# A change to a kernel

A Trainium2 kernel in Tile. Each change is traced through the code before it is run; then its result is given, and at the end why.

## The inputs

From the reference program:

~~~python
D_MODEL = 1024
BATCH = 1
SEQ = 512
DEPTH = 2
DEC_BATCH = 1
DEC_SEQ = 64
PAST_LEN = 1024
CHUNK = 64
POOL_WIDTH = 512
POOL_GROUPS = 4
POOL_GROUP_WIDTH = POOL_WIDTH // POOL_GROUPS
POOL_WINDOWS = (2, 4, 8, 16)
POOL_STATE = max(POOL_WINDOWS) - 1
N_HEADS = 8
HEAD_DIM = 64
ATTN_WIDTH = N_HEADS * HEAD_DIM
IDX_HEADS = 8
IDX_DIM = 32
TOPK_MAX = 256
QUERY_BLOCK = 128
ROPE_THETA = 10000.0
EPS = 1e-6
IN_SIZES = (POOL_WIDTH, POOL_WIDTH, ATTN_WIDTH, ATTN_WIDTH, ATTN_WIDTH,
            IDX_HEADS * IDX_DIM, IDX_DIM, IDX_HEADS, ATTN_WIDTH, D_MODEL, D_MODEL)
IN_COLS = sum(IN_SIZES)
kernel_name = 'streaming_pool_dsa_hybrid_step'
_drawn_inputs = setup_inputs
def setup_inputs(seed: int = 0) -> dict:
    key = jax.random.key(seed)
    ks = jax.random.split(key, 16)
    f32 = jnp.float32
    return {
        'x_prompt': jax.random.normal(ks[0], (BATCH, SEQ, D_MODEL), f32),
        'x_sample': jax.random.normal(ks[1], (DEC_BATCH, DEC_SEQ, D_MODEL), f32),
        'cache_k': jax.random.normal(ks[2], (DEPTH, DEC_BATCH, PAST_LEN, N_HEADS, HEAD_DIM), f32),
        'cache_v': jax.random.normal(ks[3], (DEPTH, DEC_BATCH, PAST_LEN, N_HEADS, HEAD_DIM), f32),
        'cache_kidx': jax.random.normal(ks[4], (DEPTH, DEC_BATCH, PAST_LEN, IDX_DIM), f32),
        'state_pool': jax.random.normal(ks[5], (DEPTH, DEC_BATCH, POOL_STATE, POOL_WIDTH), f32),
        'norm_g': 1.0 + 0.02 * jax.random.normal(ks[6], (DEPTH, D_MODEL), f32),
        'w_in': jax.random.normal(ks[7], (DEPTH, D_MODEL, IN_COLS), f32) * D_MODEL ** -0.5,
        'w_pool_mix': jax.random.normal(ks[8], (DEPTH, POOL_GROUPS, POOL_GROUP_WIDTH, POOL_GROUP_WIDTH), f32) * POOL_GROUP_WIDTH ** -0.5,
        'pool_scale': 1.0 + 0.02 * jax.random.normal(ks[9], (DEPTH, POOL_WIDTH), f32),
        'w_pool_out': jax.random.normal(ks[10], (DEPTH, POOL_WIDTH, D_MODEL), f32) * POOL_WIDTH ** -0.5,
        'w_attn_out': jax.random.normal(ks[11], (DEPTH, ATTN_WIDTH, D_MODEL), f32) * ATTN_WIDTH ** -0.5,
        'w_o': jax.random.normal(ks[12], (DEPTH, D_MODEL, D_MODEL), f32) * D_MODEL ** -0.5,
        'final_norm_g': 1.0 + 0.02 * jax.random.normal(ks[13], (D_MODEL,), f32),
    }
def setup_inputs(seed=0):
    import zlib
    import numpy as np
    out = dict(_drawn_inputs(seed))
    spreads = {}
    factors = {'pool_scale': 6.945,
     'final_norm_g': 7.502,
     'cache_k': 3.334,
     'cache_v': 2.703,
     'cache_kidx': 3.03}
    for name, (base, spread) in spreads.items():
        noise = np.random.default_rng([zlib.crc32(name.encode()), seed]).standard_normal(out[name].shape)
        drawn = base * np.exp(spread * noise) if base else spread * noise
        out[name] = __import__('jax').numpy.asarray(drawn.astype(out[name].dtype))
    for name, factor in factors.items():
        out[name] = (out[name] * factor).astype(out[name].dtype)
    return out
~~~

## The kernel

This version passes the check below. Parts that the changes do not touch are left out, as marked.

~~~python
from contextlib import ExitStack
import numpy as np
import concourse.bass as bass
import concourse.tile as tile
from concourse import mybir
from concourse._compat import with_exitstack
from concourse.masks import make_identity
F32 = mybir.dt.float32
F32R = mybir.dt.float32r
AF = mybir.ActivationFunctionType
OP = mybir.AluOpType
P = 128
D = 1024
TP = 512
TS = 64
T = TP + TS
HT = T // 2
DEPTH = 2
PAST = 1024
NS = PAST + TS
NSH = NS // 2
NH = 8
HD = 64
ID = 32
WIN = (2, 4, 8, 16)
PST = 15
EPS = 1e-6
KP = 128
KS_SEL = 256
NEG_OUT = -3.0e38
NEG_SEL = -3.4e38
NEG_CUT = -3.2e38
NEG_MASK = -1.0e30
SHUF = list(range(16, 32)) + list(range(16))
PTW = 13 * P
NPROB = 8
NTMP = 8
NQ = 18
ROOM = 1.0
EPS_T = 0.15
MARGIN = 0.7
UNITS = 4
ORDER = [(n, i) for n in ("u", "z") for i in range(4)]
for _m in range(4):
    ORDER += [("gp", 2 * _m), ("gp", 2 * _m + 1), ("po", _m)]
for _m in range(4):
    ORDER += [("k", _m), ("q", _m), ("v", _m)]
ORDER += [("za", i) for i in range(4)] + [("ga", i) for i in range(8)]
class Plan:
    DVE_2X = ("tensor_scalar", "tensor_copy")
    def __init__(self):
        self.free = dict.fromkeys(("pe", "act", "dve", "pool", "dma"), 0.0)
        self.there = {}
        self.todo = []
        self.last = {}
        self.rings = {}
        self.func = None
    @property
    def now(self):
        return self.free["pe"]
    @staticmethod
    def span(ap):
        dims = ap.ap
        step, n = dims[0]
        p, lo = divmod(ap.offset, step) if step else (0, ap.offset)
        hi = lo
        for s, k in dims[1:]:
            if s < 0:
                lo += s * (k - 1)
            else:
                hi += s * (k - 1)
        return p, p + n, lo, hi + 1
    def ready(self, ap, eng=None):
        p0, p1, lo, hi = self.span(ap)
        return max((t + (0.0 if by == eng == "pe" else late) for a, b, c, d, t, by, late in self.there.get(ap.tensor.name, ())
                    if a < p1 and p0 < b and c < hi and lo < d), default=0.0)
    def wrote(self, ap, t, by=None, late=0.0):
        r = self.span(ap)
        had = self.there.setdefault(ap.tensor.name, [])
        had[:] = [x for x in had if not (r[0] <= x[0] and x[1] <= r[1] and r[2] <= x[2] and x[3] <= r[3])]
        had.append(r + (t, by, late))
    def cost(self, eng, op, out, ins, func):
        n = 1
        for k in out.shape[1:]:
            n *= k
        from_psum = any(x.space == bass.MemoryType.PSUM for x in ins)
        if eng == "pe":
            rows = max(n, 4 if op == "transpose" else 1)
            if op == "transpose":
                return 0.107 * n / P
            return max(n / 2400.0, 0.03) if ins[0].dtype == F32R else 4 * max(n, 64) / 2400.0
        if eng == "act":
            t = 0.07 + 0.84e-3 * n
            if func is not None and func not in (AF.Copy, AF.Square, AF.Relu) and func != self.func:
                self.func = func
                t += 1.3
            return t
        if eng == "dve":
            if op in ("max", "tensor_reduce"):
                n = 1
                for k in ins[0].shape[1:]:
                    n *= k
            return 0.08 + (0.53e-3 if op in self.DVE_2X and not from_psum else 1.04e-3) * n
        if eng == "pool":
            return 0.14 + (2.13e-3 if op == "tensor_tensor" else 0.75e-3) * n
        return 0.5
    def run(self, eng, op, args, kw):
        outs, ins = [], []
        named = dict(kw)
        pos = list(args)
        for key in ("out", "accum_out"):
            if named.get(key) is not None:
                outs.append(named.pop(key))
        if "out" not in kw and pos:
            outs.insert(0, pos.pop(0))
        func = None
        for x in pos + list(named.values()):
            if hasattr(x, "tensor"):
                ins.append(x)
            elif isinstance(x, AF):
                func = x
        start = max([self.free[eng]] + [self.ready(x, eng) for x in ins] + [self.ready(x, eng) for x in outs])
        end = start + self.cost(eng, op, outs[0], ins, func)
        self.free[eng] = end
        late = 0.12
        if eng == "dma":
            n = 1
            for k in outs[0].shape[1:]:
                n *= k
            late = 2.0 + 4 * outs[0].shape[0] * n / 180e3
        for x in outs:
            self.wrote(x, end, eng, late)
        for x in outs + ins:
            self.last[x.tensor.name] = end
    def slot(self, tag, n, tile_):
        ring = self.rings.setdefault(tag, [])
        if len(ring) == n:
            self.wrote(tile_, self.last.get(ring.pop(0), 0.0))
        ring.append(tile_.tensor.name)
        return tile_
    def need(self, eng, *aps, room=None):
        now, e = self.now, self.free[eng]
        if room is not None and e - now > room:
            return False
        t = max([self.ready(x, eng) for x in aps], default=0.0)
        return t <= (now - MARGIN if eng == "pe" else max(e, now) + EPS_T)
    def start(self, gen, rank=1):
        item = [rank, len(self.todo), gen, None]
        self.todo.append(item)
        self.todo.sort(key=lambda x: x[0])
        self.step(item)
        return item
    def step(self, item):
        try:
            item[3] = next(item[2])
        except StopIteration:
            if item in self.todo:
                self.todo.remove(item)
    def pump(self):
        on = True
        while on:
            on = False
            for item in list(self.todo):
                if item[3]():
                    self.step(item)
                    on = True
                    break
    def finish(self, *items):
        while any(x in self.todo for x in items):
            self.pump()
            if any(x in self.todo for x in items):
                self.free["pe"] += 0.1
class Engine:
    def __init__(self, plan, name, engine):
        self.plan, self.name, self.engine = plan, name, engine
    def __getattr__(self, op):
        f = getattr(self.engine, op)
        def call(*args, **kw):
            self.plan.run(self.name, op, args, kw)
            return f(*args, **kw)
        return call
@with_exitstack
def encoder_step(ctx: ExitStack, tc: tile.TileContext, a: dict):
    nc = tc.nc
    plan = Plan()
    pe, act, dve, pool, dma = (Engine(plan, n, e) for n, e in (
        ("pe", nc.tensor), ("act", nc.scalar), ("dve", nc.vector), ("pool", nc.gpsimd), ("dma", nc.sync)))
    need, start = plan.need, plan.start
    one = ctx.enter_context(tc.tile_pool(name="one", bufs=1))
    rot = ctx.enter_context(tc.tile_pool(name="rot", bufs=1))
    psum = ctx.enter_context(tc.tile_pool(name="psum", bufs=1, space=bass.MemoryType.PSUM))
    dram = ctx.enter_context(tc.tile_pool(name="dram", bufs=1, space=bass.MemoryType.DRAM))
    ctx.enter_context(tc.manual_schedule())
    def fix(name, shape, dtype=F32):
        return one.tile(shape, dtype, name=name)
    def tmp(n=T, dtype=F32):
        return rot.tile([P, 608], dtype, name="tmp", tag="tmp", bufs=NTMP)[:, :n]
    def quart(dtype=F32):
        return rot.tile([P, 2 * T], dtype, name="quart", tag="quart", bufs=NQ)
    def big(dtype=F32R):
        return rot.tile([P, 3584], dtype, name="big", tag="big", bufs=2)
    def prob():
        return rot.tile([P, 512], F32, name="prob", tag="prob", bufs=NPROB)
    def ps_mm():
        return plan.slot("mm", 2, psum.tile([P, 2, 512], F32, name="mm", tag="mm", bufs=2))
    def ps_s():
        return plan.slot("sm", 4, psum.tile([P, 512], F32, name="sm", tag="sm", bufs=4))
    def halves(x):
        return x.rearrange("p (a b) -> p a b", a=2)
    def when(cond, fn, rank=1):
        def go():
            yield cond
            fn()
        return start(go(), rank)
# ... lines 215 to 218 left out
    state = {"load": 0, "split": 0, "next": 0}
    def load_to(n):
        while state["load"] < min(n, len(pieces)):
            i = state["load"]
            l, j = pieces[i]
            raw_of[i] = rot.tile([P, 1024], F32, name="raw", tag="raw", bufs=3)
            dma.dma_start(raw_of[i], a["w"][l, j])
            state["load"] += 1
    def split_to(n):
        while state["split"] < min(n, len(pieces)):
            i = state["split"]
            load_to(i + 1)
            x = raw_of.pop(i)
            w = rot.tile([P, 2, 1024], F32R, name="whl", tag="whl", bufs=3)
            act.copy(w[:, 0], x)
            pool.tensor_tensor(w[:, 1], x, w[:, 0].bitcast(F32), op=OP.subtract)
            split_of[i] = w
            state["split"] += 1
    def weights():
        i = state["next"]
        state["next"] += 1
        split_to(i + 1)
        load_to(i + 4)
        w = split_of.pop(i)
        return w, i
    def split(h, lo, src, engine_l=None):
        act.copy(h, src)
        (engine_l or pool).tensor_tensor(lo, src, h.bitcast(F32), op=OP.subtract)
    ident = fix("ident", [P, P])
    make_identity(nc, ident)
    ones = fix("ones", [P, 1])
    dve.memset(ones, 1.0)
    scratch = fix("scratch", [P, 1])
    def preload(func):
        act.activation(scratch, ones, func)
    preload(AF.Sqrt)
    gains = fix("gains", [P, DEPTH + 1, 8])
    pscale = fix("pscale", [P, DEPTH, 4])
    icnt = fix("icnt", [P, 4, PST])
    spool = fix("spool", [P, DEPTH, 4, PST])
    def small_consts():
        dma.dma_start(pscale, a["pool_scale"])
        dma.dma_start(icnt, a["icnt"])
        dma.dma_start(spool, a["state"])
    mask0 = fix("mask0", [P, P])
    dve.memset(mask0, 0.0)
# ... lines 265 to 276 left out
    pool.memset(kiw.bitcast(F32), 0.0)
    Rt = fix("Rt", [P, T])
    Ct = fix("Ct", [P, T])
    St = fix("St", [P, T])
    rcol = fix("rcol", [P, 5, 4])
    wcol = fix("wcol", [P, 4, 8])
    tau = fix("tau", [P, 8])
    stat = fix("stat", [P, 2, 64])
    n_stat = [0]
    def stats():
        i = n_stat[0] % 16
        n_stat[0] += 1
        return stat[:, 0, 4 * i:4 * i + 4]
    qs_d = [[[dram.tile([P, T - P], F32, name=f"qs_{l}_{i}_{b}") for b in range(2)] for i in range(2)] for l in range(DEPTH)]
    x1 = [dram.tile([P, T], F32, name=f"x1_{m}") for m in range(8)]
    mp_d = [[dram.tile([P, T], F32, name=f"mp_{l}_{m}") for m in range(8)] for l in range(DEPTH)]
    def product(ps, w, xh, xl, nk, off=0):
        for k in range(nk):
            c = slice(off + k * P, off + (k + 1) * P)
            wh, wl = w[:, 0, c], w[:, 1, c]
            for s in range(2):
                cols = slice(s * HT, (s + 1) * HT)
                h, lo = xh[k // 2][:, (k % 2) * T:(k % 2 + 1) * T][:, cols], xl[k // 2][:, (k % 2) * T:(k % 2 + 1) * T][:, cols]
                o = ps[:, s, :HT]
                pe.matmul(o, lhsT=wh, rhs=h, start=k == 0, stop=False)
                pe.matmul(o, lhsT=wh, rhs=lo, start=False, stop=False)
                pe.matmul(o, lhsT=wl, rhs=h, start=False, stop=k == nk - 1)
            plan.pump()
    def block(xh, xl, nk=8):
        w, i = weights()
        split_to(i + 3)
        ps = ps_mm()
        product(ps, w, xh, xl, nk)
        return ps
    class Entry:
        def __init__(self, l):
            self.l = l
            self.h = [quart(F32R) for _ in range(4)] if l < DEPTH else None
            self.lo = [quart(F32R) for _ in range(4)] if l < DEPTH else None
            self.acc = rot.tile([P, T], F32, name="acc", tag="acc", bufs=1)
        def add(self, k, x):
            c = slice((k % 2) * T, (k % 2 + 1) * T)
            g = gains[:, self.l, k:k + 1]
            if self.h is not None:
                h = self.h[k // 2][:, c]
                act.activation(h, x, AF.Copy, scale=g)
                dve.scalar_tensor_tensor(self.lo[k // 2][:, c], x, g, h.bitcast(F32), op0=OP.mult, op1=OP.subtract)
            if k == 0:
                act.activation(self.acc, x, AF.Square)
            else:
                sq = tmp()
                act.activation(sq, x, AF.Square)
                (dve if k % 2 else pool).tensor_tensor(self.acc, sq, self.acc, op=OP.add)
        def added(self, k, x):
            c = slice((k % 2) * T, (k % 2 + 1) * T)
            g = gains[:, self.l, k:k + 1]
            yield lambda: need("act", x)
            if self.h is not None:
                h = self.h[k // 2][:, c]
                act.activation(h, x, AF.Copy, scale=g)
            sq = tmp() if k else self.acc
            act.activation(sq, x, AF.Square)
            if self.h is not None:
                yield lambda: need("dve", h)
                dve.scalar_tensor_tensor(self.lo[k // 2][:, c], x, g, h.bitcast(F32), op0=OP.mult, op1=OP.subtract)
            if k:
                eng = "dve" if k % 2 else "pool"
                yield lambda: need(eng, sq, self.acc)
                (dve if k % 2 else pool).tensor_tensor(self.acc, sq, self.acc, op=OP.add)
        def norm_a(self):
            ps = ps_s()
            for j in range(5):
                t0 = min(j * P, T - P)
                pe.matmul(ps[:, j:j + 1], lhsT=self.acc[:, t0:t0 + P], rhs=ones, start=True, stop=True)
            ms, r, u = rcol[:, :, 0], rcol[:, :, 1], rcol[:, :, 2]
            dve.tensor_scalar(ms, ps[:, 0:5], 1.0 / D, EPS, op0=OP.mult, op1=OP.add)
            act.activation(u, ms, AF.Sqrt)
            dve.reciprocal(r, u)
            dve.tensor_tensor(u, r, r, op=OP.mult)
            dve.tensor_tensor(u, u, ms, op=OP.mult)
            dve.tensor_scalar(u, u, -0.5, 1.5, op0=OP.mult, op1=OP.add)
            dve.tensor_tensor(r, r, u, op=OP.mult)
        def norm_b(self):
            ps, ps2 = ps_s(), ps_s()
            for j in range(5):
                pe.transpose((ps[:, j * P:(j + 1) * P] if j < 4 else ps2[:, :P]), rcol[:, j, 1:2].to_broadcast([P, P]), ident)
            act.copy(Rt[:, :TP], ps)
            dve.tensor_copy(Rt[:, TP:], ps2[:, P - TS:P])
    def prepare_ki(l):
        rk = rot.tile([P, 1024], F32, name="raw", tag="raw", bufs=3)
        rki = rk[:, :320].rearrange("p (k c) -> p k c", k=8)
        dma.dma_start(rk[:, :320], a["w_ki"][l])
        def ki_split():
            act.copy(kiw[:, :, 0:40], rki)
            pool.tensor_tensor(kiw[:, :, 64:104], rki, kiw[:, :, 0:40].bitcast(F32), op=OP.subtract)
        return ki_split
    def layer(l, x):
        xh, xl = x.h, x.lo
        def table(name):
            t = tmp()
            dma.dma_start(t, a["rope"][name])
            return t
        load_to(state["next"] + 2)
        ci_raw, si_raw = table(0), table(1)
        rc = quart()[:, :PAST]
        dma.dma_start(rc, a["c_kidx"][l])
        wm = quart()
        dma.dma_start(wm[:, :512], a["w_mix"][l])
        ps_k = ps_mm()
        for k in range(8):
            c = (k % 2) * T
            for s in range(2):
                cols = slice(c + s * HT, c + (s + 1) * HT)
                pe.matmul(ps_k[:, s, :HT], lhsT=kiw[:, k], rhs=xh[k // 2][:, cols], start=k == 0, stop=False)
                pe.matmul(ps_k[:, s, :HT], lhsT=kiw[:, k], rhs=xl[k // 2][:, cols], start=False, stop=k == 7)
        kt = tmp()
        act.copy(halves(kt[0:40]), ps_k[64:104, :, :HT])
        kr = tmp()
        dve.tensor_tensor(halves(kr[0:40]), ps_k[0:40, :, :HT], halves(kt[0:40]), op=OP.add)
        x.norm_a()
        ps_q0 = block(xh, xl)
        x.norm_b()
        CI, SI = tmp(), tmp()
        dve.tensor_tensor(CI, ci_raw, Rt, op=OP.mult)
        dve.tensor_tensor(SI, si_raw, Rt, op=OP.mult)
        QS = big()
        QSv = QS.rearrange("p (h t) -> p h t", h=8)
        done = set()
        def rope(ps, out, C, S):
            sh = tmp()
            dve.stream_shuffle(halves(sh), ps, SHUF)
            dve.tensor_tensor(halves(out), ps, halves(C), op=OP.mult)
            return sh
        def qi_out(b, ps):
            qr = tmp()
            sh = rope(ps[:, :, :HT], qr, CI, SI)
            h, lo = tmp(dtype=F32R), tmp(dtype=F32R)
            dve.tensor_tensor(sh, sh, SI, op=OP.mult)
            dve.tensor_tensor(qr, qr, sh, op=OP.add)
            def go():
                yield lambda: need("act", qr)
                act.copy(h, qr)
                yield lambda: need("dve", h)
                dve.tensor_tensor(lo, qr, h.bitcast(F32), op=OP.subtract)
                for i, s in enumerate((h, lo)):
                    yield lambda: need("dma", s)
                    dma.dma_start(qs_d[l][i][b], s[:, P:T].bitcast(F32))
                for i in range(4):
                    src = qs_d[l][i % 2][b]
                    yield lambda: need("dma", src)
                    dma.dma_start(QSv[32 * i:32 * i + 32, 4 * b:4 * b + 4, :].bitcast(F32),
                                  src.rearrange("(m r) t -> r m t", m=4))
                done.add(("qi", b))
            start(go(), 0)
        qi_out(0, ps_q0)
        ko = tmp()
        sh = tmp()
        KS = quart(F32R)[:, :T]
        dve.stream_shuffle(sh[0:32], kr[0:32], SHUF)
        dve.tensor_tensor(kr[32:40], kr[32:40], Rt[32:40], op=OP.mult)
        pool.tensor_tensor(sh[0:32], sh[0:32], SI[0:32], op=OP.mult)
        pool.tensor_tensor(ko[0:32], kr[0:32], CI[0:32], op=OP.mult)
        pool.tensor_tensor(ko[0:32], ko[0:32], sh[0:32], op=OP.add)
        KC = quart(F32R)[:, :PAST]
        wmx = quart(F32R)
        def ki_stack():
            yield lambda: need("act", ko[0:32])
            act.copy(KS[0:32], ko[0:32])
            act.copy(KS[32:64], ko[0:32])
            yield lambda: need("pool", KS[0:64])
            for r in (64, 96):
                pool.tensor_tensor(KS[r:r + 32], ko[0:32], KS[0:32].bitcast(F32), op=OP.subtract)
            dma.dma_start(a["o_kidx"][l], ko[0:32])
            yield lambda: need("pe", kr[32:40])
            ps = ps_s()
            for j in range(4):
                t0 = P * j if j else T - P
                pe.matmul(ps[:, 8 * j:8 * j + 8], lhsT=kr[32:40, t0:t0 + P], rhs=ident[32:40, 32:40], start=True, stop=True)
            dve.tensor_scalar(wcol[:, 1:4], ps[:, 8:32].rearrange("p (j h) -> p j h", j=3), 8 ** -0.5, None, op0=OP.mult)
            dve.tensor_scalar(wcol[0:64, 0, 0:4], ps[64:128, 0:8:2], 8 ** -0.5, None, op0=OP.mult)
            dve.tensor_scalar(wcol[64:128, 0, 0:4], ps[64:128, 1:8:2], 8 ** -0.5, None, op0=OP.mult)
            yield lambda: need("act", rc, room=1.0)
            act.copy(KC, rc)
            yield lambda: need("dve", KC, room=1.0)
            dve.tensor_tensor(KC[64:128], rc[64:128], KC[64:128].bitcast(F32), op=OP.subtract)
            done.add("ki")
            yield lambda: need("act", wm, room=1.0)
            act.copy(wmx[:, 0:512], wm[:, :512])
            yield lambda: need("pool", wmx, room=1.0)
            pool.tensor_tensor(wmx[:, 512:1024], wm[:, :512], wmx[:, 0:512].bitcast(F32), op=OP.subtract)
            done.add("wm")
        start(ki_stack(), 1)
        ps_q1 = block(xh, xl)
        qi_out(1, ps_q1)
        macc = quart()
        sacc = quart()
        smask = sacc
        def room(*aps):
            return lambda: need("dve", *aps, room=ROOM)
        def score_room(*aps):
            return lambda: need("pe", *aps) and need("dve", room=ROOM) and need("act", room=ROOM)
        def select():
            mv = {1: macc[:, 0:256], 2: macc[:, 256:640], 3: macc[:, 640:1152]}
# ... lines 480 to 483 left out
            for j in (1, 2, 3):
                n = P * (j + 1)
                acc = mv[j]
                for h in range(8):
                    yield score_room(QS, KS, wcol)
                    ps = ps_s()
                    pe.matmul(ps[:, :n], lhsT=QSv[:, h, (j - 1) * P:j * P], rhs=KS[:, :n], start=True, stop=True)
                    r = prob()
                    act.activation(r[:, :n], ps[:, :n], AF.Relu, scale=ID ** -0.5)
                    w = wcol[:, j, h:h + 1]
                    if h == 0:
                        dve.tensor_scalar(acc, r[:, :n], w, 0.0, op0=OP.mult, op1=OP.add)
                    else:
                        dve.scalar_tensor_tensor(acc, r[:, :n], w, acc, op0=OP.mult, op1=OP.add)
                dve.memset(acc[0:64, n - 64:n], NEG_OUT)
            yield from top((1, mv[1]), (2, mv[2]), (3, mv[3]))
            for hp in range(4):
                for c0, n in ((0, 512), (512, 512), (PAST, TS)):
                    yield score_room(QSs, KC)
                    ps = ps_s()
                    rhs = KC[:, c0:c0 + n] if c0 < PAST else KS[:, TP:]
                    pe.matmul(ps[:, :n], lhsT=QSs[:, hp * P:(hp + 1) * P], rhs=rhs, start=True, stop=True)
                    r = prob()
                    act.activation(r[:, :n], ps[:, :n], AF.Relu, scale=ID ** -0.5)
                    acc = sacc[:, c0:c0 + n]
                    w = wcol[:, 0, hp:hp + 1]
                    if hp == 0:
                        dve.tensor_scalar(acc, r[:, :n], w, 0.0, op0=OP.mult, op1=OP.add)
                    else:
                        dve.scalar_tensor_tensor(acc, r[:, :n], w, acc, op0=OP.mult, op1=OP.add)
            sw = quart()
            yield lambda: need("act", sacc, room=1.0)
# ... lines 516 to 576 left out
        pst = rot.tile([P, 4, 2, PST], F32, name="pst", tag="pst", bufs=1)
        pooled = {}
        def u_job(g):
# ... lines 580 to 586 left out
            W = 2 * PST + T
            n = W - PST
            def go():
                yield lambda: need("pool", ux)
                pool.tensor_copy(pst[:, g, 0], ux[:, TP:TP + PST])
                pool.tensor_copy(pst[:, g, 1], ux[:, W - PST:W])
                s, lo = ux, 0
                sums = [tmp(608) for _ in range(2 if g else 1)]
                for i in range(g + 1):
                    d = 1 << i
                    t = sums[i % 2]
                    yield room(s)
                    dve.tensor_tensor(t[:, lo + d:W], s[:, lo + d:W], s[:, lo:W - d], op=OP.add)
                    s, lo = t, lo + d
                pl = tmp(608)
                yield room()
                dve.scalar_tensor_tensor(pl[:, :n], s[:, PST:W], 1.0 / WIN[g], ux[:, PST:W], op0=OP.mult, op1=OP.subtract)
                dve.tensor_tensor(pl[:, 0:PST], s[:, PST:2 * PST], icnt[:, g], op=OP.mult)
                dve.tensor_tensor(pl[:, 0:PST], pl[:, 0:PST], ux[:, PST:2 * PST], op=OP.subtract)
                ph = quart(F32R)
                yield lambda: need("act", pl)
                act.copy(ph[:, :TP], pl[:, :TP])
                act.copy(ph[:, TP:T], pl[:, TP + PST:n])
                yield lambda: need("pool", ph[:, :T])
                pool.tensor_tensor(ph[:, T:T + TP], pl[:, :TP], ph[:, :TP].bitcast(F32), op=OP.subtract)
                pool.tensor_tensor(ph[:, T + TP:], pl[:, TP + PST:n], ph[:, TP:T].bitcast(F32), op=OP.subtract)
                pooled[g] = ph
                if len(pooled) == 4:
                    dma.dma_start(a["o_pool"][l], pst)
# ... lines 616 to 623 left out
            def go():
                sg = tmp()
                yield lambda: need("act", zt)
                act.activation(sg, zt, AF.Sigmoid)
                yield lambda: need("pool", sg)
                pool.tensor_tensor(sg, sg, zt, op=OP.mult)
                yield lambda: g in pooled and "wm" in done and need("pe", pooled[g], wmx) and need("dve", sg, room=ROOM)
                ph = pooled.pop(g)
                wh, wl = wmx[:, g * P:(g + 1) * P], wmx[:, 512 + g * P:512 + (g + 1) * P]
                av = tmp()
                for s in range(2):
                    ps = ps_s()
                    cols = slice(s * HT, (s + 1) * HT)
                    h, lo = ph[:, :T][:, cols], ph[:, T:][:, cols]
                    pe.matmul(ps[:, :HT], lhsT=wh, rhs=h, start=True, stop=False)
                    pe.matmul(ps[:, :HT], lhsT=wh, rhs=lo, start=False, stop=False)
                    pe.matmul(ps[:, :HT], lhsT=wl, rhs=h, start=False, stop=True)
                    dve.scalar_tensor_tensor(av[:, cols], ps[:, :HT], pscale[:, l, g:g + 1], sg[:, cols], op0=OP.mult, op1=OP.mult)
                c = slice((g % 2) * T, (g % 2 + 1) * T)
                yield lambda: need("act", av)
                act.copy(ah[g // 2][:, c], av)
                yield lambda: need("pool", ah[g // 2][:, c])
                pool.tensor_tensor(al[g // 2][:, c], av, ah[g // 2][:, c].bitcast(F32), op=OP.subtract)
# ... lines 647 to 652 left out
            def go():
                yield lambda: need("act", zt)
                act.activation(zt, zt, AF.Sigmoid)
# ... lines 656 to 658 left out
        def gp_job(m):
            sgs[m] = sigmoid_gate()
        def po_job(m2):
# ... lines 662 to 665 left out
            for i in range(2):
# ... lines 667 to 669 left out
                act.copy(halves(pb), ps[:, :, :HT])
                def go(pb=pb, sg=sgs.pop(2 * m2 + i), m=2 * m2 + i):
                    yield lambda: need("pool", pb, sg)
                    pool.tensor_tensor(pb, pb, sg, op=OP.mult)
                    yield lambda: need("dma", pb)
                    dma.dma_start(mp_d[l][m], pb)
                start(go(), 2)
        def head_tables():
            for raw, t in zip((table(2), table(3)), (Ct, St)):
                yield lambda: need("pool", raw)
                pool.tensor_tensor(t, raw, Rt, op=OP.mult)
# ... lines 681 to 688 left out
            def go():
                yield lambda: need("pool", sh)
                pool.tensor_tensor(sh, sh, St, op=OP.mult)
                pool.tensor_tensor(kr, kr, sh, op=OP.add)
                yield lambda: need("act", kr)
                for e in range(2):
                    r = slice(64 * e, 64 * e + 64)
                    act.copy(kq[r, e * TP:(e + 1) * TP], kr[r, :TP])
                act.copy(kss[:, 0, p], kr[:, TP:])
                dma.dma_start(a["o_k"][l, p], kr)
                for e in range(2):
                    r = slice(64 * e, 64 * e + 64)
                    h = kq[r, e * TP:(e + 1) * TP]
                    yield lambda: need("pool", h)
                    pool.tensor_tensor(kq[64 - 64 * e:128 - 64 * e, e * TP:(e + 1) * TP], kr[r, :TP], h.bitcast(F32), op=OP.subtract)
                pool.tensor_tensor(kss[:, 1, p], kr[:, TP:], kss[:, 0, p].bitcast(F32), op=OP.subtract)
                kv[p] = kq[:, :2 * TP]
# ... lines 706 to 710 left out
            def go():
                yield lambda: need("dve", sh)
                dve.tensor_tensor(sh, sh, St, op=OP.mult)
                dve.tensor_tensor(qr, qr, sh, op=OP.add)
                yield lambda: p < 2 or logits_of.get(p - 2, 0) == 8
                for e in range(2):
                    r = slice(64 * e, 64 * e + 64)
                    yield lambda: need("act", qr)
                    act.copy(qz[p % 2][0][r, e], qr[r, :TP])
                    act.copy(qzs[r, 0, p, e], qr[r, TP:])
                    act.copy(qz[p % 2][0][64 - 64 * e:128 - 64 * e, e], qr[r, :TP])
                    yield lambda: need("dve", qz[p % 2][0][r, e], qzs[r, 0, p, e])
                    dve.tensor_tensor(qz[p % 2][1][r, e], qr[r, :TP], qz[p % 2][0][r, e].bitcast(F32), op=OP.subtract)
                    dve.tensor_tensor(qzs[r, 1, p, e], qr[r, TP:], qzs[r, 0, p, e].bitcast(F32), op=OP.subtract)
                q_there.add(p)
# ... lines 726 to 732 left out
            def go():
                yield lambda: need("pe", vt) and need("act", room=1.0)
                pv = ps_s()
                for j in range(4):
                    pe.transpose(pv[:, j * P:(j + 1) * P], vt[:, j * P:(j + 1) * P], ident)
                pv2 = ps_s()
                pe.transpose(pv2[:, :P], vt[:, T - P:T], ident)
                for j in range(5):
                    act.activation(vf[:, j * P:(j + 1) * P], pv[:, j * P:(j + 1) * P] if j < 4 else pv2[:, :P], AF.Copy,
                                   scale=rcol[:, j, 1:2])
                src = vf[:, :TP].rearrange("p (b e d) -> p b e d", b=4, e=2)
                vv = vq[:, :1024].rearrange("p (b e s d) -> p b e s d", b=4, e=2, s=2)
                yield lambda: need("act", vf, room=1.0)
                act.copy(vv[:, :, :, 0], src)
                act.copy(vss[64:128, 0, p], vf[64:128, TP:TP + P])
                dma.dma_start(a["o_v"][l, p], vf[:, :TP + P])
                yield lambda: need("pool", vq)
                pool.tensor_tensor(vv[:, :, :, 1], src, vv[:, :, :, 0].bitcast(F32), op=OP.subtract)
                pool.tensor_tensor(vss[64:128, 1, p], vf[64:128, TP:TP + P], vss[64:128, 0, p].bitcast(F32), op=OP.subtract)
                vv_of[p] = vq
                v_there.add(p)
# ... lines 754 to 820 left out
        def sample():
            lms, sts = {}, {}
            def part(p, name):
                raw = rot.tile([P, 1024], F32, name="raw", tag="raw", bufs=3)
# ... lines 825 to 910 left out
        outs = []
# ... lines 912 to 949 left out
        mh = [quart(F32R) for _ in range(4)]
        ml = [quart(F32R) for _ in range(4)]
        mps = {}
        def merged(m):
            if m < 8:
                mps[m] = tmp()
                dma.dma_start(mps[m], mp_d[l][m])
        merged(0)
        last = []
        for m2 in range(4):
            w, n = weights()
            split_to(n + 3)
            for i in range(2):
                m = 2 * m2 + i
                merged(m + 1)
                if i == 0:
                    act.activation(gr[m2], gr[m2], AF.Sigmoid)
                ps = ps_mm()
                product(ps, w, oh, ol, 4, off=512 * i)
                c = slice(i * T, (i + 1) * T)
                zt = gr[m2][:, c]
                dve.tensor_tensor(halves(zt), ps[:, :, :HT], halves(zt), op=OP.mult)
                dve.tensor_tensor(zt, zt, mps.pop(m), op=OP.add)
                def go(m2=m2, c=c, zt=zt):
                    yield lambda: need("act", zt)
                    act.copy(mh[m2][:, c], zt)
                    yield lambda: need("dve", mh[m2][:, c])
                    dve.tensor_tensor(ml[m2][:, c], zt, mh[m2][:, c].bitcast(F32), op=OP.subtract)
                last.append(start(go(), 1))
        plan.finish(*last)
        del oh, ol
        preload(AF.Sqrt)
        nxt = Entry(l + 1)
        xs = {}
        def residual(m):
            if m < 8:
                xs[m] = tmp()
                dma.dma_start(xs[m], a["x"][m] if l == 0 else x1[m])
        residual(0)
        yo = []
        last = []
        for m in range(8):
            residual(m + 1)
            if m == 3 and l + 1 < DEPTH:
                ki_split = prepare_ki(l + 1)
            ps = block(mh, ml)
            if m == 3 and l + 1 < DEPTH:
                ki_split()
            r = xs.pop(m)
            if l + 1 < DEPTH:
                xn = r
            else:
                if m % 2 == 0:
                    yo.append(quart())
                xn = yo[-1][:, (m % 2) * T:(m % 2 + 1) * T]
            dve.tensor_tensor(halves(xn), ps[:, :, :HT], halves(r), op=OP.add)
            def go(m=m, xn=xn):
                if l + 1 < DEPTH:
                    dma.dma_start(x1[m], xn)
                yield from nxt.added(m, xn)
            last.append(start(go(), 1))
        plan.finish(*last)
        return nxt, yo
    x = Entry(0)
    xt = {}
    for k in range(8):
        xt[k] = tmp()
        dma.dma_start(xt[k], a["x"][k])
        if k == 0:
            dma.dma_start(gains, a["gains"])
            ki_split = prepare_ki(0)
        if k == 1:
            ki_split()
        if k in (3, 6):
            load_to(1 + (k == 6))
        x.add(k, xt.pop(k))
        if k == 6:
            split_to(1)
    small_consts()
    for l in range(DEPTH):
        x, yo = layer(l, x)
    x.norm_a()
    x.norm_b()
    for k in range(8):
        t = yo[k // 2][:, (k % 2) * T:(k % 2 + 1) * T]
        g = gains[:, DEPTH, k:k + 1]
        dve.scalar_tensor_tensor(t, t, g, Rt, op0=OP.mult, op1=OP.mult)
        dma.dma_start(a["o_y"][k], t)
HEAD_ORDER = [h * 16 + s * 32 + i for h in range(2) for s in range(2) for i in range(16)]
def _pieces():
    at = dict(zip(("u", "z", "q", "k", "v", "qi", "ki", "wi", "za", "gp", "ga"),
                  np.cumsum([0, 512, 512, 512, 512, 512, 256, 32, 8, 512, 1024]).tolist()))
    cols = lambda n, b: at[n] + P * b + np.arange(P)
    heads = lambda n, p: at[n] + np.concatenate([(2 * p + e) * HD + np.array(HEAD_ORDER) for e in range(2)])
    win = lambda c: ("w_in", c)
    seq = [win(cols("qi", b)) for b in range(2)]
    for n, i in ORDER:
        seq.append(("w_pool_out", i) if n == "po" else win((heads if n in "kq" else cols)(n, i)))
    seq += [("w_attn_out", m) for m in range(4)]
    seq += [("w_o", m) for m in range(8)]
    return seq, at
def _shapes_only():
    pos = np.concatenate([np.arange(TP), PAST + np.arange(TS)]).astype(np.float32)
    out = np.empty((4, P, T), np.float32)
    for n, d in ((0, ID), (2, HD)):
        inv = (10000.0 ** (-np.arange(0, d, 2, dtype=np.float32) / np.float32(d)).astype(np.float64)).astype(np.float32)
        ang = (pos[None, :] * inv[:, None]).astype(np.float32).astype(np.float64)
        r = np.arange(P)
        f = (r % 32) % 16 + (16 * ((r % 64) // 32) if d == HD else 0)
        sign = np.where(r % 32 < 16, -1.0, 1.0)[:, None]
        out[n] = np.cos(ang)[f].astype(np.float32)
        out[n + 1] = (sign * np.sin(ang)[f]).astype(np.float32)
    icnt = np.empty((P, 4, PST), np.float32)
    for g, w in enumerate(WIN):
        icnt[:, g] = (1.0 / np.minimum(np.arange(PST) + 1, w)).astype(np.float32)
    return out, icnt
_OUT_SHAPES = {
    "o_y": (8, P, T), "o_k": (DEPTH, 4, P, T), "o_v": (DEPTH, 4, P, 5 * P), "o_kidx": (DEPTH, ID, T),
    "o_pool": (DEPTH, P, 4, 2, PST),
}
def kernel(**inputs):
# ... lines 1071 to 1073 left out
    seq, at = _pieces()
# ... lines 1075 to 1078 left out
    rows = lambda w: w.reshape(-1, P, w.shape[1]).transpose(1, 0, 2)
    w = np.empty((DEPTH, len(seq), P, 1024), np.float32)
    for l in range(DEPTH):
        for j, (name, what) in enumerate(seq):
# ... lines 1083 to 1100 left out
    arrays["c_kidx"] = c(np.tile(inp["cache_kidx"][:, 0].transpose(0, 2, 1), (1, 4, 1)))
# ... lines 1102 to 1105 left out
    for n, v in arrays.items():
        v = c(v)
        feeds[f"in_{n}_dram"] = v
        args[n] = nc.dram_tensor(f"in_{n}_dram", v.shape, F32, kind="ExternalInput").ap()
    for n, shape in _OUT_SHAPES.items():
        args[n] = nc.dram_tensor(f"out_{n}_dram", shape, F32, kind="ExternalOutput").ap()
# ... lines 1112 to 1123 left out
    parts = lambda t, s: c(t[:, s][:, None])
# ... lines 1125 to 1128 left out
~~~

## The check

Each version is built for the chip and then run in the instruction-level simulator with its race detector on. The run must end, and the outputs must be finite and agree with the reference within bounds. A version can fail by a data race, a semaphore race, a deadlock, NaN or inf, wrong values, a read of memory that it has not written, or a refusal by the build. The simulator fills memory that was never written with NaN and refuses most reads of bytes that still belong to an earlier tile. Tile gives a tile its slot at its first write; tiles of one tag take their slots in the order in which the code first writes them, while other ready work may be reordered; a deadlock over slots is found when the kernel is built.

## Change 1, to the kernel above

~~~diff
--- before.py
+++ after.py
@@ -40,6 +40,10 @@
 EPS_T = 0.15
 MARGIN = 0.7
 UNITS = 4
+FIRST_DVE = (1, 3, 5, 7)
+NORM_B = 3
+CUT = 320
+END_POOL = ((2, 3), (3,))
 ORDER = [(n, i) for n in ("u", "z") for i in range(4)]
 for _m in range(4):
     ORDER += [("gp", 2 * _m), ("gp", 2 * _m + 1), ("po", _m)]
@@ -79,7 +83,7 @@
         had = self.there.setdefault(ap.tensor.name, [])
         had[:] = [x for x in had if not (r[0] <= x[0] and x[1] <= r[1] and r[2] <= x[2] and x[3] <= r[3])]
         had.append(r + (t, by, late))
-    def cost(self, eng, op, out, ins, func):
+    def cost(self, eng, op, out, ins, func, accum):
         n = 1
         for k in out.shape[1:]:
             n *= k
@@ -88,9 +92,9 @@
             rows = max(n, 4 if op == "transpose" else 1)
             if op == "transpose":
                 return 0.107 * n / P
-            return max(n / 2400.0, 0.03) if ins[0].dtype == F32R else 4 * max(n, 64) / 2400.0
+            return 0.003 + (max(n / 2400.0, 0.03) if ins[0].dtype == F32R else 4 * max(n, 64) / 2400.0)
         if eng == "act":
-            t = 0.07 + 0.84e-3 * n
+            t = 0.06 + 0.84e-3 * n + 0.1 * (len(ins) > 1) + 0.1 * accum
             if func is not None and func not in (AF.Copy, AF.Square, AF.Relu) and func != self.func:
                 self.func = func
                 t += 1.3
@@ -100,7 +104,8 @@
                 n = 1
                 for k in ins[0].shape[1:]:
                     n *= k
-            return 0.08 + (0.53e-3 if op in self.DVE_2X and not from_psum else 1.04e-3) * n
+            twice = op in self.DVE_2X and not from_psum and not accum
+            return 0.07 + (0.53e-3 if twice else 1.04e-3) * n + (0.05 if op == "scalar_tensor_tensor" else 0.0)
         if eng == "pool":
             return 0.14 + (2.13e-3 if op == "tensor_tensor" else 0.75e-3) * n
         return 0.5
@@ -120,7 +125,7 @@
             elif isinstance(x, AF):
                 func = x
         start = max([self.free[eng]] + [self.ready(x, eng) for x in ins] + [self.ready(x, eng) for x in outs])
-        end = start + self.cost(eng, op, outs[0], ins, func)
+        end = start + self.cost(eng, op, outs[0], ins, func, len(outs) > 1)
         self.free[eng] = end
         late = 0.12
         if eng == "dma":
@@ -290,17 +295,19 @@
     qs_d = [[[dram.tile([P, T - P], F32, name=f"qs_{l}_{i}_{b}") for b in range(2)] for i in range(2)] for l in range(DEPTH)]
     x1 = [dram.tile([P, T], F32, name=f"x1_{m}") for m in range(8)]
     mp_d = [[dram.tile([P, T], F32, name=f"mp_{l}_{m}") for m in range(8)] for l in range(DEPTH)]
+    def step(ps, w, xh, xl, k, nk, off=0, parts=((0, 0, HT), (1, HT, T))):
+        c = slice(off + k * P, off + (k + 1) * P)
+        wh, wl = w[:, 0, c], w[:, 1, c]
+        for s, t0, t1 in parts:
+            cols = slice((k % 2) * T + t0, (k % 2) * T + t1)
+            h, lo = xh[k // 2][:, cols], xl[k // 2][:, cols]
+            o = ps[:, s, :t1 - t0]
+            pe.matmul(o, lhsT=wh, rhs=h, start=k == 0, stop=False)
+            pe.matmul(o, lhsT=wh, rhs=lo, start=False, stop=False)
+            pe.matmul(o, lhsT=wl, rhs=h, start=False, stop=k == nk - 1)
     def product(ps, w, xh, xl, nk, off=0):
         for k in range(nk):
-            c = slice(off + k * P, off + (k + 1) * P)
-            wh, wl = w[:, 0, c], w[:, 1, c]
-            for s in range(2):
-                cols = slice(s * HT, (s + 1) * HT)
-                h, lo = xh[k // 2][:, (k % 2) * T:(k % 2 + 1) * T][:, cols], xl[k // 2][:, (k % 2) * T:(k % 2 + 1) * T][:, cols]
-                o = ps[:, s, :HT]
-                pe.matmul(o, lhsT=wh, rhs=h, start=k == 0, stop=False)
-                pe.matmul(o, lhsT=wh, rhs=lo, start=False, stop=False)
-                pe.matmul(o, lhsT=wl, rhs=h, start=False, stop=k == nk - 1)
+            step(ps, w, xh, xl, k, nk, off)
             plan.pump()
     def block(xh, xl, nk=8):
         w, i = weights()
@@ -314,19 +321,6 @@
             self.h = [quart(F32R) for _ in range(4)] if l < DEPTH else None
             self.lo = [quart(F32R) for _ in range(4)] if l < DEPTH else None
             self.acc = rot.tile([P, T], F32, name="acc", tag="acc", bufs=1)
-        def add(self, k, x):
-            c = slice((k % 2) * T, (k % 2 + 1) * T)
-            g = gains[:, self.l, k:k + 1]
-            if self.h is not None:
-                h = self.h[k // 2][:, c]
-                act.activation(h, x, AF.Copy, scale=g)
-                dve.scalar_tensor_tensor(self.lo[k // 2][:, c], x, g, h.bitcast(F32), op0=OP.mult, op1=OP.subtract)
-            if k == 0:
-                act.activation(self.acc, x, AF.Square)
-            else:
-                sq = tmp()
-                act.activation(sq, x, AF.Square)
-                (dve if k % 2 else pool).tensor_tensor(self.acc, sq, self.acc, op=OP.add)
         def added(self, k, x):
             c = slice((k % 2) * T, (k % 2 + 1) * T)
             g = gains[:, self.l, k:k + 1]
@@ -336,20 +330,35 @@
                 act.activation(h, x, AF.Copy, scale=g)
             sq = tmp() if k else self.acc
             act.activation(sq, x, AF.Square)
-            if self.h is not None:
+            if self.h is None:
+                act.activation(x, x, AF.Copy, scale=g)
+            else:
                 yield lambda: need("dve", h)
                 dve.scalar_tensor_tensor(self.lo[k // 2][:, c], x, g, h.bitcast(F32), op0=OP.mult, op1=OP.subtract)
             if k:
                 eng = "dve" if k % 2 else "pool"
                 yield lambda: need(eng, sq, self.acc)
                 (dve if k % 2 else pool).tensor_tensor(self.acc, sq, self.acc, op=OP.add)
-        def norm_a(self):
+        def first(self, k, x):
+            c = slice((k % 2) * T, (k % 2 + 1) * T)
+            g = gains[:, self.l, k:k + 1]
+            h = self.h[k // 2][:, c]
+            if k % 2:
+                dve.tensor_scalar(h, x, g, None, op0=OP.mult)
+            else:
+                act.activation(h, x, AF.Copy, scale=g)
+            dve.scalar_tensor_tensor(self.lo[k // 2][:, c], x, g, h.bitcast(F32), op0=OP.mult, op1=OP.subtract)
+            sq = tmp() if k else self.acc
+            act.activation(sq, x, AF.Square)
+            if k:
+                (dve if k in FIRST_DVE else pool).tensor_tensor(self.acc, sq, self.acc, op=OP.add)
+        def norm_a(self, starts=(0, P, 2 * P, 3 * P, T - P)):
+            n = len(starts)
             ps = ps_s()
-            for j in range(5):
-                t0 = min(j * P, T - P)
+            for j, t0 in enumerate(starts):
                 pe.matmul(ps[:, j:j + 1], lhsT=self.acc[:, t0:t0 + P], rhs=ones, start=True, stop=True)
-            ms, r, u = rcol[:, :, 0], rcol[:, :, 1], rcol[:, :, 2]
-            dve.tensor_scalar(ms, ps[:, 0:5], 1.0 / D, EPS, op0=OP.mult, op1=OP.add)
+            ms, r, u = rcol[:, :n, 0], rcol[:, :n, 1], rcol[:, :n, 2]
+            dve.tensor_scalar(ms, ps[:, :n], 1.0 / D, EPS, op0=OP.mult, op1=OP.add)
             act.activation(u, ms, AF.Sqrt)
             dve.reciprocal(r, u)
             dve.tensor_tensor(u, r, r, op=OP.mult)
@@ -370,35 +379,56 @@
             act.copy(kiw[:, :, 0:40], rki)
             pool.tensor_tensor(kiw[:, :, 64:104], rki, kiw[:, :, 0:40].bitcast(F32), op=OP.subtract)
         return ki_split
-    def layer(l, x):
+    def layer(l, x, arrive):
         xh, xl = x.h, x.lo
         def table(name):
             t = tmp()
             dma.dma_start(t, a["rope"][name])
             return t
-        load_to(state["next"] + 2)
+        if l == 0:
+            for k in range(3):
+                arrive(k)
+        w, n = weights()
+        if l:
+            split_to(n + 3)
         ci_raw, si_raw = table(0), table(1)
         rc = quart()[:, :PAST]
         dma.dma_start(rc, a["c_kidx"][l])
         wm = quart()
         dma.dma_start(wm[:, :512], a["w_mix"][l])
-        ps_k = ps_mm()
+        ps_k, ps_q0 = ps_mm(), ps_mm()
         for k in range(8):
+            if k == 7:
+                plan.finish(*x.coming)
+            if 3 <= k + 2 < 8:
+                arrive(k + 2)
             c = (k % 2) * T
             for s in range(2):
                 cols = slice(c + s * HT, c + (s + 1) * HT)
                 pe.matmul(ps_k[:, s, :HT], lhsT=kiw[:, k], rhs=xh[k // 2][:, cols], start=k == 0, stop=False)
                 pe.matmul(ps_k[:, s, :HT], lhsT=kiw[:, k], rhs=xl[k // 2][:, cols], start=False, stop=k == 7)
+            step(ps_q0, w, xh, xl, k, 8)
+            plan.pump()
+            if l == 0 and k in (4, 6):
+                split_to(k // 2)
         kt = tmp()
         act.copy(halves(kt[0:40]), ps_k[64:104, :, :HT])
         kr = tmp()
         dve.tensor_tensor(halves(kr[0:40]), ps_k[0:40, :, :HT], halves(kt[0:40]), op=OP.add)
         x.norm_a()
-        ps_q0 = block(xh, xl)
-        x.norm_b()
-        CI, SI = tmp(), tmp()
-        dve.tensor_tensor(CI, ci_raw, Rt, op=OP.mult)
-        dve.tensor_tensor(SI, si_raw, Rt, op=OP.mult)
+        if l == 0:
+            small_consts()
+        w, n = weights()
+        split_to(n + 3)
+        ps_q1 = ps_mm()
+        for k in range(8):
+            step(ps_q1, w, xh, xl, k, 8)
+            plan.pump()
+            if k == NORM_B:
+                x.norm_b()
+                CI, SI = tmp(), tmp()
+                dve.tensor_tensor(CI, ci_raw, Rt, op=OP.mult)
+                dve.tensor_tensor(SI, si_raw, Rt, op=OP.mult)
         QS = big()
         QSv = QS.rearrange("p (h t) -> p h t", h=8)
         done = set()
@@ -466,7 +496,6 @@
             pool.tensor_tensor(wmx[:, 512:1024], wm[:, :512], wmx[:, 0:512].bitcast(F32), op=OP.subtract)
             done.add("wm")
         start(ki_stack(), 1)
-        ps_q1 = block(xh, xl)
         qi_out(1, ps_q1)
         macc = quart()
         sacc = quart()
@@ -992,49 +1021,85 @@
             residual(m + 1)
             if m == 3 and l + 1 < DEPTH:
                 ki_split = prepare_ki(l + 1)
+            if l + 1 == DEPTH and m % 2 == 0:
+                yo.append(quart())
+            if l + 1 == DEPTH and m >= 6:
+                continue
             ps = block(mh, ml)
             if m == 3 and l + 1 < DEPTH:
                 ki_split()
             r = xs.pop(m)
-            if l + 1 < DEPTH:
-                xn = r
-            else:
-                if m % 2 == 0:
-                    yo.append(quart())
-                xn = yo[-1][:, (m % 2) * T:(m % 2 + 1) * T]
+            xn = r if l + 1 < DEPTH else yo[-1][:, (m % 2) * T:(m % 2 + 1) * T]
             dve.tensor_tensor(halves(xn), ps[:, :, :HT], halves(r), op=OP.add)
             def go(m=m, xn=xn):
                 if l + 1 < DEPTH:
                     dma.dma_start(x1[m], xn)
                 yield from nxt.added(m, xn)
             last.append(start(go(), 1))
-        plan.finish(*last)
-        return nxt, yo
+        nxt.coming = last
+        if l + 1 < DEPTH:
+            return nxt
+        def square(m, s, t0, t1, ps):
+            xn = yo[-1][:, (m % 2) * T + t0:(m % 2) * T + t1]
+            dve.tensor_tensor(xn, ps[:, s, :t1 - t0], xs[m][:, t0:t1], op=OP.add)
+            sq = tmp()[:, t0:t1]
+            yield lambda: need("act", xn)
+            act.activation(sq, xn, AF.Square)
+            act.activation(xn, xn, AF.Copy, scale=gains[:, DEPTH, m:m + 1])
+            yield lambda: need("dve", sq)
+            dve.tensor_tensor(nxt.acc[:, t0:t1], sq, nxt.acc[:, t0:t1], op=OP.add)
+        def ending(s, t0, t1, starts, before):
+            n = t1 - t0
+            yield lambda: not any(b in plan.todo for b in before) and need("pe", nxt.acc[:, t0:t1])
+            nxt.norm_a(starts)
+            yield lambda: need("pe", rcol)
+            po = ps_s()
+            for j in range(len(starts)):
+                pe.transpose(po[:, j * P:(j + 1) * P], rcol[:, j, 1:2].to_broadcast([P, P]), ident)
+            act.copy(Rt[:, t0:t0 + 2 * P], po[:, :2 * P])
+            if len(starts) > 2:
+                act.copy(Rt[:, t0 + 2 * P:t1], po[:, 5 * P - n:3 * P])
+            R = Rt[:, t0:t1].unsqueeze(1).to_broadcast([P, 2, n])
+            for q in range(4):
+                eng = "pool" if q in END_POOL[s] else "dve"
+                y = halves(yo[q])[:, :, t0:t1]
+                yield lambda: need(eng, R, room=0.2)
+                (pool if eng == "pool" else dve).tensor_tensor(y, y, R, op=OP.mult)
+                yield lambda: need("dma", y)
+                dma.dma_start(a["o_y"][2 * q:2 * q + 2, :, t0:t1].rearrange("b p t -> p b t"), y)
+        wps = [(weights()[0], ps_mm()) for m in (6, 7)]
+        ends = []
+        for s, t0, t1, starts in ((0, 0, CUT, (0, P, CUT - P)), (1, CUT, T, (CUT, T - P))):
+            for m in (6, 7):
+                w, ps = wps[m - 6]
+                for k in range(8):
+                    step(ps, w, mh, ml, k, 8, parts=((s, t0, t1),))
+                    plan.pump()
+                last.append(start(square(m, s, t0, t1, ps), 0))
+            ends.append(start(ending(s, t0, t1, starts, list(last)), 2 - s))
+        plan.finish(*ends)
     x = Entry(0)
-    xt = {}
+    x.coming = []
+    xt = []
+    ki_split = None
     for k in range(8):
-        xt[k] = tmp()
-        dma.dma_start(xt[k], a["x"][k])
+        if k % 2 == 0:
+            xt.append(quart())
+        dma.dma_start(xt[-1][:, (k % 2) * T:(k % 2 + 1) * T], a["x"][k])
         if k == 0:
             dma.dma_start(gains, a["gains"])
             ki_split = prepare_ki(0)
         if k == 1:
+            load_to(1)
+    def arrive(k):
+        x.first(k, xt[k // 2][:, (k % 2) * T:(k % 2 + 1) * T])
+        if k == 0:
             ki_split()
-        if k in (3, 6):
-            load_to(1 + (k == 6))
-        x.add(k, xt.pop(k))
-        if k == 6:
+        if k == 1:
             split_to(1)
-    small_consts()
-    for l in range(DEPTH):
-        x, yo = layer(l, x)
-    x.norm_a()
-    x.norm_b()
-    for k in range(8):
-        t = yo[k // 2][:, (k % 2) * T:(k % 2 + 1) * T]
-        g = gains[:, DEPTH, k:k + 1]
-        dve.scalar_tensor_tensor(t, t, g, Rt, op0=OP.mult, op1=OP.mult)
-        dma.dma_start(a["o_y"][k], t)
+    x = layer(0, x, arrive)
+    for l in range(1, DEPTH):
+        x = layer(l, x, lambda k: None)
 HEAD_ORDER = [h * 16 + s * 32 + i for h in range(2) for s in range(2) for i in range(16)]
 def _pieces():
     at = dict(zip(("u", "z", "q", "k", "v", "qi", "ki", "wi", "za", "gp", "ga"),
~~~

### Trace

1. The hunks, in order.
   - Constants: `FIRST_DVE`, `NORM_B = 3`, `CUT = 320`, `END_POOL`.
   - `Plan.cost` and `run`: timings and an `accum` argument. They alter only when generators are released.
   - `step(...)`: one k-slice of a product, with `parts` (bank, t0, t1). `product` calls it.
   - `Entry`: `add` removed and `first` added. `added` scales x in place when `h is None`. `norm_a` takes `starts`.
   - `layer` head: `arrive`, an interleave of `ps_k` and `ps_q0`, `finish(*x.coming)` at k 7, `ps_q1` moved earlier with `norm_b` inside it, and `small_consts` moved.
   - `layer` tail: no finish between layers; in the last layer products 6 and 7 are split at column 320, with `square` and `ending`.
   - Top level: the input goes to `quart` tiles instead of `tmp`.

2. `cost` gains one parameter, and its only printed caller passes `len(outs) > 1`. `need` and `ready` keep their forms, so the cost hunks move instructions and change no operand.

3. `step` columns. k=0: `slice(0, 288)` and `slice(288, 576)`. k=3: base 576, giving 576:864 and 864:1152. k=7: tile 3, the same columns. These match the old nested slices. Output is `ps[:, s, :288]`, 1152 bytes, inside one 2 KiB bank. `start=k == 0` begins each bank and `stop=k == nk - 1` ends it.

4. Do layer 0 inputs arrive before their matmuls? `arrive(0..2)` runs first. At k=0 the test `3 <= k + 2` is false; k=1 gives arrive(3), k=5 gives arrive(7), and k=6 gives 8, which is excluded. Every slice k is written before `xh[k // 2]` is read. `gains` is loaded at k=0 of the DMA loop, ahead of `first`. `acc` is first written by the Square at k=0 and accumulated afterwards.

5. `first` for odd k uses `dve.tensor_scalar(h, x, g, None, op0=OP.mult)`: a [P,1] fp32 scalar, SBUF in, F32R out. `lo = x*g - h` is taken from the value actually written, so the split stays consistent with either engine's rounding.

6. `raw` has 3 slots. Writes: rk, p0, then p1, p2, p3 through `load_to(4)`. rk is read in `ki_split` (arrive 0) and p0 in `split_to(1)` (arrive 1), both before `weights()`. So p1, p2, p3 fit. At k=4 and 6 pieces 1 and 2 are split; `whl` then holds 0, 1, 2. The second `weights()` loads p4 beside p3. `split_to(4)` takes piece 0's slot after all `ps_q0` matmuls are issued. No later reader holds a slot.

7. `mm` has 2 slots of 2 banks, `sm` has 4 banks: 8 in all. `ps_k` and `ps_q0` are open together in different banks, so one `start` does not clear the other's written-bits; per the Trainium skill's PSUM page, a first matmul clears only its own bank. `ps_q1` needs a slot while `ps_q0` waits for `qi_out(0)`. `ps_k` was read by the `kt` copy and the `kr` add before that, so its slot is free.

8. `quart` (18 slots), layer 0: xt 4, h 4, lo 4, rc, wm make 14. All xt readers are issued by k=5, before KS, KC, wmx, macc and sacc. Layer 1 start: mh 4, ml 4, new h 4, lo 4, rc, wm make exactly 18, and mh and ml are already past their readers. That closes the quart question.

9. Could `tmp` (8 slots) block now that no product separates `start(ki_stack(), 1)` from `qi_out(1, ps_q1)`? No pump lies between them. Live then: kr, CI, SI, qr0, ko, plus new sh1 and qr1, which is 7. Tiles h0 and lo0 exist only as unwritten names. After `qi_out(1)` has issued its adds, CI, SI and sh1 are dead: kr, ko, qr0, qr1, with h0, lo0, h1, lo1 at worst, make 8. Further tiles come after the next product, whose pumps drain these. The u_job body is partly left out, so the exact later count is not formed.

10. Layer 1 reads `xh` before `plan.finish(*x.coming)` at k=7. Can slice 6 be missing? Job 6 starts before the eighth `block`, which pumps eight times at roughly 1 µs each, and six more pumps follow at k=0..5. Its waits before slice 6 is written are one ACT and one DVE readiness with no `room`. Slices 0 to 5 are older still. Slice 7 is forced by the finish, which stands before its matmul and before `norm_a` reads `acc`. So the order holds, by model time for slice 6 and by statement for slice 7.

11. `norm_b` moved: `rcol` comes from `norm_a` before the loop. CI and SI are first read in `qi_out(0)`, after the loop. `small_consts` precedes all printed readers of `pscale` and `icnt`.

12. Last layer, m=6 and 7: `yo.append` occurs at m=6, then `continue`; `xs[6]` and `xs[7]` stay. `weights()` for both was covered by `split_to(i + 3)` at m=5. `whl` holds 5, 6, 7. Parts: s=0 columns 0:320, s=1 columns 320:576 (256 wide), separate banks, each starting at k=0. `square` reads bank s while PE writes another bank or tile.

13. `square`: xn = ps + x, then Square, then scaling by gain, in that order. `added` does the same for m below 6. The gain once applied at the end is therefore applied once here, after the square.

14. `ending(0)`: starts 0, 128, 192. Rt[0:256] comes from po[0:256]. The rest comes from po[640-320 : 384] = po[320:384], the upper half of the block for tokens 192..319, hence tokens 256..319. Correct. `ending(1)`: starts 320 and 448, Rt[320:576] from po[0:256]. Correct.

15. Both endings share `rcol`. Could `norm_a` of ending 1 (rank 1) come between ending 0's `norm_a` and its transposes? Ending 0 is released about 2 µs into the second column part and needs a few µs to the transposes. The second part is 16 steps of three 256-column matmuls, about 5.3 µs. Ending 1 must then also wait for its last `square` plus `MARGIN`. Ending 0 stays ahead, though by model time only.

16. Output: y is [P,2,n] on partition dim 0. R is a step-0 SBUF read, legal for VectorE and GpSimd. `before` makes every scaling of the multiplied columns precede the multiply. q 0..3 with two column ranges cover all of `o_y` once. `finish(*ends)` drains both. `item in list` compares generators by identity, so no false match occurs.

17. No certain fault appears. The riskiest new access is the `rcol` reuse, closed by `yield lambda: not any(b in plan.todo for b in before) and need("pe", ...)` together with the length of the second part. Next is slice 6 in layer 1, closed by the pumps of the preceding block. Slot pressure in unprinted jobs remains a residual risk. The forecast is that the version passes.

Verdict before the run: it passes the check (chance of passing: 80 in 100).

### Result

The version passed the check.

## Why change 1 passed

A near version deadlocked:

~~~text
DeadlockException: Deadlock detected!
Tile raw_173 (needed by I-174, InstDMACopy from kernel.py::184) is waiting for a slot of tag 'raw' (without tag= or offset=, a tile's tag is its name) of pool 'rot' (bufs=3); all of that tag's slots are held by raw_152, raw_169, raw_171.
If the tiles on a line above must be live at the same time, raise bufs= for their tag or give some of them another tag.
  line 1169, in kernel: with tile.TileContext(nc) as tc:
~~~

From that version to this one (the hunks that bear on the fault; 10 others are left out):

~~~diff
--- before.py
+++ after.py
@@ -385,4 +386,7 @@
             dma.dma_start(t, a["rope"][name])
             return t
+        if l == 0:
+            for k in range(3):
+                arrive(k)
         w, n = weights()
         if l:
@@ -397,5 +401,6 @@
             if k == 7:
                 plan.finish(*x.coming)
-            arrive(k)
+            if 3 <= k + 2 < 8:
+                arrive(k + 2)
             c = (k % 2) * T
             for s in range(2):
~~~

The place where the near version failed is the `raw` ring (bufs=3) at the head of layer 0. The ki weights and piece 0 already have slots when `weights()` runs `load_to(i + 4)`, which loads pieces 1, 2 and 3. That fits if both earlier tiles have had their last read in program order.

This version ensures it with `if l == 0: for k in range(3): arrive(k)` placed before `w, n = weights()`. `arrive(0)` calls `ki_split()`, the last reader of the ki tile, and `arrive(1)` calls `split_to(1)`, the reader of piece 0.

The near version called `weights()` first and `arrive(k)` only inside the k loop. `weights()` could still free piece 0 by its own `split_to(i + 1)`, but `ki_split()` was not yet issued. Pieces 1 and 2 then filled the ring beside the ki tile, and piece 3 waited for a read placed after it.

The message fits: raw_173 (likely piece 3) waits while raw_152 (likely the ki weights), raw_169 and raw_171 (likely pieces 1 and 2) hold all slots. The rule, from the message and the settled slot behaviour, is that a tile cannot take a slot before the last reader of the tile that holds it has run, so the build deadlocks when the readers that would free a slot are themselves held behind the waiting load. The build stopped, so nothing reached a chip.

The trace in hindsight. The forecast was right. Step 6 decided it: it counted the `raw` ring and saw both early tiles read "before `weights()`", exactly what the near version lacked. The last step nevertheless ranked `rcol` reuse and slice 6 as riskiest and left this ring out.

Step 10 is false in "roughly 1 µs each": a `block` step is six 288-column matmuls at 0.123, so about 0.74 µs by the plan's model. Its conclusion stands. Step 16 says `item in list` "compares generators by identity"; the items are lists, compared by identity and then element by element, with the same outcome.

Step 15's "about 2 µs" is a guess. Step 9 could not form later `tmp` counts because of left-out lines. The pass settles the build-time slot doubts, and slice 6 and `rcol` order for this schedule in the simulator.

To carry over. When prefetch loads move earlier in a manually scheduled kernel, list every tile still holding a slot of that tag and check that its last reader is issued before the load that needs the slot.
